# Separate scheduled step for the square root of the row norms, with new schedule weights and a later slot for the final norms

A Trainium2 kernel in raw Bass, reviewed for correctness before it was run.

## The reference

~~~python
import jax, jax.numpy as jnp
from jax import lax
import numpy as np
D_MODEL = 1024
BATCH = 1
SEQ = 512
DEPTH = 2
DEC_BATCH = 8
DEC_SEQ = 1
PAST_LEN = 1024
PAGE_SIZE = 128
N_EVEN = (DEPTH + 1) // 2
N_ODD = DEPTH // 2
D_CONV = D_MODEL // 2
CONV_W = 3
N_HEADS_B = 8
HEAD_DIM_B = (D_MODEL // 2) // N_HEADS_B
D_ATT = N_HEADS_B * HEAD_DIM_B
DILATED_PAIRS = ((128, 1), (512, 4), (2048, 16))
WINDOW_MAX = max(w for w, _ in DILATED_PAIRS)
ATT_BLOCK = 128
NEG_INF = -1e30
POOL_WINDOWS = (2, 4, 8, 16)
POOL_GROUP = D_MODEL // len(POOL_WINDOWS)
POOL_STATE = max(POOL_WINDOWS) - 1
PEER_HEADS = 8
PEER_QDIM = 256
PEER_HALF = PEER_QDIM // 2
N_KEYS = 128
N_EXPERTS = N_KEYS * N_KEYS
PEER_TOPK = 16
PEER_CHUNK = 256
NORM_EPS = 1e-6
kernel_name = 'hybrid_conv_dilated_pool_peer_step'
def rms_norm(x, g):
    x32 = x.astype(jnp.float32)
    r = lax.rsqrt(jnp.mean(x32 * x32, axis=-1, keepdims=True) + NORM_EPS)
    return (x32 * r).astype(x.dtype) * g
def split_projection(h, w_in):
    p = h @ w_in
    cuts = [D_CONV, 2 * D_CONV, 3 * D_CONV, 3 * D_CONV + D_ATT, 3 * D_CONV + 2 * D_ATT]
    return jnp.split(p, cuts, axis=-1)
def gated_short_conv(gate_b, u_hist, conv_w):
    T = gate_b.shape[1]
    y = conv_w[0] * u_hist[:, 0:T]
    for i in range(1, CONV_W):
        y = y + conv_w[i] * u_hist[:, i:i + T]
    return gate_b * y
def to_heads(t):
    return t.reshape(t.shape[0], t.shape[1], N_HEADS_B, HEAD_DIM_B)
def dilated_branch_prompt(q, k, v, window, dil):
    b, S, H, hd = q.shape
    n_back = window // dil
    L = S // dil
    nb = -(-L // ATT_BLOCK)
    pad_end = nb * ATT_BLOCK - L
    def residues(t):
        return t.reshape(b, L, dil, H, hd).transpose(0, 2, 1, 3, 4).reshape(b * dil, L, H, hd)
    qb = jnp.pad(residues(q), ((0, 0), (0, pad_end), (0, 0), (0, 0))).reshape(b * dil, nb, ATT_BLOCK, H, hd)
    def band(t):
        tb = jnp.pad(residues(t), ((0, 0), (ATT_BLOCK, pad_end), (0, 0), (0, 0)))
        tb = tb.reshape(b * dil, nb + 1, ATT_BLOCK, H, hd)
        return jnp.concatenate([tb[:, :-1], tb[:, 1:]], axis=2)
    kb, vb = band(k), band(v)
    s = jnp.einsum('bnqhd,bnkhd->bnhqk', qb, kb)
    qi = jnp.arange(ATT_BLOCK)[:, None]
    ki = jnp.arange(2 * ATT_BLOCK)[None, :]
    dist = qi + ATT_BLOCK - ki
    key_pos = (jnp.arange(nb) * ATT_BLOCK - ATT_BLOCK)[:, None, None] + ki[None]
    mask = ((dist >= 0) & (dist <= n_back))[None] & (key_pos >= 0)
    s = jnp.where(mask[None, :, None], s, NEG_INF)
    m = jnp.max(s, axis=-1, keepdims=True)
    p = jnp.exp(s - m)
    den = jnp.sum(p, axis=-1)
    o = jnp.einsum('bnhqk,bnkhd->bnqhd', p, vb) / den.transpose(0, 1, 3, 2)[..., None]
    lse = (m[..., 0] + jnp.log(den)).transpose(0, 1, 3, 2)
    o = o.reshape(b * dil, nb * ATT_BLOCK, H, hd)[:, :L]
    lse = lse.reshape(b * dil, nb * ATT_BLOCK, H)[:, :L]
    o = o.reshape(b, dil, L, H, hd).transpose(0, 2, 1, 3, 4).reshape(b, S, H, hd)
    lse = lse.reshape(b, dil, L, H).transpose(0, 2, 1, 3).reshape(b, S, H)
    return o, lse
def dilated_branch_sample(q, k_all, v_all, window, dil, wb):
    T = q.shape[1]
    n_back = window // dil
    idx = wb + jnp.arange(T)[:, None] - jnp.arange(n_back + 1)[None, :] * dil
    valid = idx >= 0
    idx = jnp.maximum(idx, 0)
    kg = k_all[:, idx]
    vg = v_all[:, idx]
    s = jnp.einsum('bthd,btjhd->bhtj', q, kg)
    s = jnp.where(valid[None, None], s, NEG_INF)
    m = jnp.max(s, axis=-1, keepdims=True)
    p = jnp.exp(s - m)
    den = jnp.sum(p, axis=-1)
    o = jnp.einsum('bhtj,btjhd->bthd', p, vg) / den.transpose(0, 2, 1)[..., None]
    lse = (m[..., 0] + jnp.log(den)).transpose(0, 2, 1)
    return o, lse
def combine_branches(branches):
    o = jnp.stack([br[0] for br in branches])
    lse = jnp.stack([br[1] for br in branches])
    wts = jax.nn.softmax(lse, axis=0)
    return jnp.sum(wts[..., None] * o, axis=0)
def even_mixer_prompt(h, w_in, conv_w, w_out):
    b, S, _ = h.shape
    gate_b, gate_c, xv, q, k, v = split_projection(h, w_in)
    u_hist = jnp.pad(gate_c * xv, ((0, 0), (CONV_W - 1, 0), (0, 0)))
    y_a = gated_short_conv(gate_b, u_hist, conv_w)
    q, k, v = to_heads(q), to_heads(k), to_heads(v)
    qf = q.astype(jnp.float32) * HEAD_DIM_B ** -0.5
    kf, vf = k.astype(jnp.float32), v.astype(jnp.float32)
    y_b = combine_branches([dilated_branch_prompt(qf, kf, vf, w, d) for w, d in DILATED_PAIRS])
    y_b = y_b.reshape(b, S, D_ATT).astype(h.dtype)
    out = jnp.concatenate([y_a, y_b], axis=-1) @ w_out
    wb = min(WINDOW_MAX, S)
    return out, u_hist[:, -(CONV_W - 1):], k[:, S - wb:], v[:, S - wb:]
def even_mixer_sample(h, conv_state, k_state, v_state, w_in, conv_w, w_out):
    b, T, _ = h.shape
    gate_b, gate_c, xv, q, k, v = split_projection(h, w_in)
    u_hist = jnp.concatenate([conv_state.astype(h.dtype), gate_c * xv], axis=1)
    y_a = gated_short_conv(gate_b, u_hist, conv_w)
    q, k, v = to_heads(q), to_heads(k), to_heads(v)
    wb = k_state.shape[1]
    k_all = jnp.concatenate([k_state.astype(h.dtype), k], axis=1)
    v_all = jnp.concatenate([v_state.astype(h.dtype), v], axis=1)
    qf = q.astype(jnp.float32) * HEAD_DIM_B ** -0.5
    kf, vf = k_all.astype(jnp.float32), v_all.astype(jnp.float32)
    y_b = combine_branches([dilated_branch_sample(qf, kf, vf, w, d, wb) for w, d in DILATED_PAIRS])
    y_b = y_b.reshape(b, T, D_ATT).astype(h.dtype)
    out = jnp.concatenate([y_a, y_b], axis=-1) @ w_out
    return out, u_hist[:, -(CONV_W - 1):], k_all[:, -wb:], v_all[:, -wb:]
def pool_mix(u, pool_w, pool_b, pool_scale, n_out):
    b, L, _ = u.shape
    u32 = u.astype(jnp.float32)
    csum = jnp.concatenate([jnp.zeros_like(u32[:, :1]), jnp.cumsum(u32, axis=1)], axis=1)
    rows = jnp.arange(1, L + 1, dtype=jnp.float32)
    groups = []
    for g, w in enumerate(POOL_WINDOWS):
        c = csum[:, :, g * POOL_GROUP:(g + 1) * POOL_GROUP]
        lagged = jnp.pad(c[:, :L + 1 - w], ((0, 0), (w - 1, 0), (0, 0)))
        mean = (c[:, 1:] - lagged) / jnp.minimum(rows, w)[None, :, None]
        groups.append(mean - u32[:, :, g * POOL_GROUP:(g + 1) * POOL_GROUP])
    y = jnp.stack(groups, axis=2)[:, L - n_out:].astype(u.dtype)
    y = jnp.einsum('btgc,gcd->btgd', y, pool_w) + pool_b
    return y.reshape(b, n_out, D_MODEL) * pool_scale
def peer_ffn(h, wq, subkeys, u_tab, v_tab):
    b, T, D = h.shape
    n = b * T
    chunk = min(PEER_CHUNK, n)
    n_chunks = -(-n // chunk)
    hc = jnp.pad(h.reshape(n, D), ((0, n_chunks * chunk - n), (0, 0))).reshape(n_chunks, chunk, D)
    sk = subkeys.astype(jnp.float32)
    def retrieve(hb):
        q = (hb @ wq).astype(jnp.float32).reshape(chunk, PEER_HEADS, 2, PEER_HALF)
        s = jnp.einsum('nhcd,hckd->nhck', q, sk)
        sv, si = lax.top_k(s, PEER_TOPK)
        cand = (sv[:, :, 0, :, None] + sv[:, :, 1, None, :]).reshape(chunk, PEER_HEADS, PEER_TOPK * PEER_TOPK)
        cs, ci = lax.top_k(cand, PEER_TOPK)
        i1 = jnp.take_along_axis(si[:, :, 0], ci // PEER_TOPK, axis=-1)
        i2 = jnp.take_along_axis(si[:, :, 1], ci % PEER_TOPK, axis=-1)
        expert = i1 * N_KEYS + i2
        g = jax.nn.softmax(cs, axis=-1)
        act = jax.nn.gelu(jnp.einsum('nd,nhkd->nhk', hb, u_tab[expert]).astype(jnp.float32), approximate=False)
        return jnp.einsum('nhk,nhkd->nd', (g * act).astype(hb.dtype), v_tab[expert])
    out = lax.map(retrieve, hc)
    return out.reshape(n_chunks * chunk, D)[:n].reshape(b, T, D)
def setup_inputs(seed: int = 0) -> dict:
    key = jax.random.key(seed)
    ks = jax.random.split(key, 20)
    f32 = jnp.float32
    wb = min(WINDOW_MAX, PAST_LEN)
    def nrm(k, shape, scale):
        return jax.random.normal(k, shape, f32) * scale
    return {
        'x_prompt': nrm(ks[0], (BATCH, SEQ, D_MODEL), 1.0),
        'x_sample': nrm(ks[1], (DEC_BATCH, DEC_SEQ, D_MODEL), 1.0),
        'state_conv': nrm(ks[2], (N_EVEN, DEC_BATCH, CONV_W - 1, D_CONV), 1.0),
        'state_win_k': nrm(ks[3], (N_EVEN, DEC_BATCH, wb, N_HEADS_B, HEAD_DIM_B), 1.0),
        'state_win_v': nrm(ks[4], (N_EVEN, DEC_BATCH, wb, N_HEADS_B, HEAD_DIM_B), 1.0),
        'state_pool': nrm(ks[5], (N_ODD, DEC_BATCH, POOL_STATE, D_MODEL), 1.0),
        'norm_mix': 1.0 + nrm(ks[6], (DEPTH, D_MODEL), 0.1),
        'w_in_ab': nrm(ks[7], (N_EVEN, D_MODEL, 3 * D_CONV + 3 * D_ATT), D_MODEL ** -0.5),
        'conv_w': nrm(ks[8], (N_EVEN, CONV_W, D_CONV), 0.5),
        'w_out_ab': nrm(ks[9], (N_EVEN, D_CONV + D_ATT, D_MODEL), (D_CONV + D_ATT) ** -0.5),
        'pool_w': nrm(ks[10], (N_ODD, len(POOL_WINDOWS), POOL_GROUP, POOL_GROUP), POOL_GROUP ** -0.5),
        'pool_b': nrm(ks[11], (N_ODD, len(POOL_WINDOWS), POOL_GROUP), 0.01),
        'pool_scale': 1.0 + nrm(ks[12], (N_ODD, D_MODEL), 0.1),
        'norm_ffn': 1.0 + nrm(ks[13], (DEPTH, D_MODEL), 0.1),
        'peer_wq': nrm(ks[14], (DEPTH, D_MODEL, PEER_HEADS * PEER_QDIM), D_MODEL ** -0.5),
        'peer_subkeys': nrm(ks[15], (DEPTH, PEER_HEADS, 2, N_KEYS, PEER_HALF), PEER_HALF ** -0.5),
        'peer_u': nrm(ks[16], (DEPTH, N_EXPERTS, D_MODEL), D_MODEL ** -0.5),
        'peer_v': nrm(ks[17], (DEPTH, N_EXPERTS, D_MODEL), 0.2),
        'norm_final': 1.0 + nrm(ks[18], (D_MODEL,), 0.1),
    }
def reference(x_prompt, x_sample, state_conv, state_win_k, state_win_v, state_pool,
              norm_mix, w_in_ab, conv_w, w_out_ab, pool_w, pool_b, pool_scale,
              norm_ffn, peer_wq, peer_subkeys, peer_u, peer_v, norm_final):
    xp, xs = x_prompt, x_sample
    conv_p, conv_s, wk_p, wk_s, wv_p, wv_s, pool_p, pool_s = [], [], [], [], [], [], [], []
    for l in range(DEPTH):
        hp = rms_norm(xp, norm_mix[l])
        hs = rms_norm(xs, norm_mix[l])
        if l % 2 == 0:
            e = l // 2
            op, cp, kp, vp = even_mixer_prompt(hp, w_in_ab[e], conv_w[e], w_out_ab[e])
            osm, cs, ksm, vsm = even_mixer_sample(hs, state_conv[e], state_win_k[e], state_win_v[e],
                                                  w_in_ab[e], conv_w[e], w_out_ab[e])
            conv_p.append(cp); conv_s.append(cs)
            wk_p.append(kp); wk_s.append(ksm)
            wv_p.append(vp); wv_s.append(vsm)
        else:
            o = l // 2
            op = pool_mix(hp, pool_w[o], pool_b[o], pool_scale[o], hp.shape[1])
            pool_p.append(hp[:, -POOL_STATE:])
            hcat = jnp.concatenate([state_pool[o].astype(hs.dtype), hs], axis=1)
            osm = pool_mix(hcat, pool_w[o], pool_b[o], pool_scale[o], hs.shape[1])
            pool_s.append(hcat[:, -POOL_STATE:])
        xp = xp + op
        xs = xs + osm
        xp = xp + peer_ffn(rms_norm(xp, norm_ffn[l]), peer_wq[l], peer_subkeys[l], peer_u[l], peer_v[l])
        xs = xs + peer_ffn(rms_norm(xs, norm_ffn[l]), peer_wq[l], peer_subkeys[l], peer_u[l], peer_v[l])
    y_prompt = rms_norm(xp, norm_final)
    y_sample = rms_norm(xs, norm_final)
    return (y_prompt, y_sample, jnp.stack(conv_p), jnp.stack(conv_s), jnp.stack(wk_p), jnp.stack(wk_s),
            jnp.stack(wv_p), jnp.stack(wv_s), jnp.stack(pool_p), jnp.stack(pool_s))
_drawn_inputs = setup_inputs
def setup_inputs(seed=0):
    import zlib
    import numpy as np
    out = dict(_drawn_inputs(seed))
    spreads = {}
    factors = {'pool_b': 6.141}
    for name, (base, spread) in spreads.items():
        noise = np.random.default_rng([zlib.crc32(name.encode()), seed]).standard_normal(out[name].shape)
        drawn = base * np.exp(spread * noise) if base else spread * noise
        out[name] = __import__('jax').numpy.asarray(drawn.astype(out[name].dtype))
    for name, factor in factors.items():
        out[name] = (out[name] * factor).astype(out[name].dtype)
    return out
~~~

## The kernel before

This version passed the check below.

Parts that the change does not touch are left out, as marked.

~~~python
import concourse.bass as bass
from concourse import mybir
from concourse.alu_op_type import AluOpType as ALU
from contextlib import ExitStack
import math
f32 = mybir.dt.float32
u32 = mybir.dt.uint32
i32 = mybir.dt.int32
ACT = mybir.ActivationFunctionType
AX = mybir.AxisListType
P = 128
D = 1024
KD = D // P
SEQ = 512
T = SEQ // P
B = 8
L = 2
NH = 8
HD = 64
DA = NH * HD
CA = DA // P
PAST = 1024
PH = 8
HC = 2 * PH
NK = 128
NE = NK * NK
TOP = 16
EPS = 1e-6
NEG = -1e30
LOWEST = -3.0e38
POOL_W = (2, 4, 8, 16)
NG = len(POOL_W)
GW = D // NG
PS = max(POOL_W) - 1
WC = P
NW = 3
NW_FIRST = 6
BT = T // 2
BN = BT * P
HT_N = BN + B
NB = 5
ACC_BANKS = (6, 4)
SLOTS = 8
ROW = 2 * D
DVE_LAG = 3
ADD_AT = 3
LEAD = 6
RUN = 3
RUNS = 3
COPIED = 112 * RUN * RUNS
DIAGS = 4
SETS = 4
PAIRS = TOP // 2
LOW = PH * B
OLDER, OLDEST = 96, 32
NKV = 4
NS = 2 * P + 1
TASKS = T * PH + 1
NORMS = ((1, 2, 0), (1, 2, 0), (3, 4), (3, 4), (1, 2), (1, 2), (3, 4, 0), (3, 4, 0), (1,), (2,), (3,), (4,), (0,))
FINAL = 8
GAINS = range(2, FINAL)
GROW = 32
def has_sample(l, b):
    return (l, b) in ((0, 0), (1, 1))
REPEATED = ((1, 0), (1, 1))
OUTPUTS_AT = {9: (0,), 10: (1, 2), 11: (3, 4), 12: (5,), 13: (6,), 14: (7,)}
def whole_pieces(l, b):
    out = []
    e = 4 * l + 2 * b
    def norm(e):
        if e in GAINS:
            out.append((("gain", e), 1.5))
        out.extend([(("squares", e), 2), (("normed", e), 2)])
    def transposed(e):
        for j in range(BT):
            for half in range(2):
                out.append((("hT", e, j, half), 1))
        if has_sample(l, b):
            out.append((("hT", e, "s", 0), 1))
    norm(e)
    if (l, b) == (0, 0):
        transposed(e)
        out.append((("small",), 1))
        for kind in "qk":
            for c in range(CA):
                out.append((("p", b, kind, c), 2.8))
        for c in range(CA):
            out.append((("p", b, "v", c), 2.8))
        for j in range(BT):
            out.append((("kn", b, j), 1))
        out.append((("own",), 1))
        for j in range(BT):
            out.append((("vn", b, j), 1))
        out.append((("vs",), 1))
        for kind in ("attend", -1), ("exp", 0), ("count", 0):
            out.append(((kind[0], b, kind[1]), 1))
        gated = [("p", b, kind, c) for kind in "cxb" for c in range(CA)]
        for m in range(BT * NH + 1):
            out.append((("attend", b, m), 0.9))
            out.append((("exp", b, m + 1), 0.9))
            if m == 8:
                out.append((("scored_sample",), 1))
                out.append((("tails", b), 1))
            if m < 12:
                out.append((gated[m], 2.8))
            out.append((("count", b, m + 1), 0.9))
            if m < 8:
                out.append((("qrep", m), 1))
            elif m == 8:
                out.append((("weighed",), 0))
            else:
                if m == 9:
                    out.append((("weights",), 1))
                for n in OUTPUTS_AT.get(m, ()):
                    out.append((("so", n), 1))
                if m == BT * NH - 1:
                    out.append((("masked",), 1))
                if m == BT * NH:
                    out.append((("gathered",), 1))
        for c in range(KD):
            out.append((("wo", b, c), 2.8))
            if c in (4, KD - 1):
                for j in (*range(BT), "s"):
# ... lines 124 to 150 left out
    else:
# ... lines 152 to 159 left out
        if b == 1:
            out.extend([(("pl", b, BT, 0), 2), (("pl", b, BT, 1), 2)])
        out.append((("mixed", b), 2))
    if b == 0:
# ... lines 164 to 169 left out
    for hc in range(0, together, 2):
        out.extend([(("q", l, b, hc + 1), 2.8), (("sc", l, b, hc), 0.2), (("sc", l, b, hc + 1), 0.2),
                    (("q", l, b, hc + 2), 2.8)])
    for hc in range(together, HC):
        if hc == 4 and (l, b) in REPEATED:
            out.append((("rep", b), 1.5))
        if hc + 1 < HC:
            out.append((("q", l, b, hc + 1), 2.8))
        out.append((("sc", l, b, hc), 0.2))
    out.append((("scored", l, b), 1))
    return out
def pieces(l, b):
    out = []
    for piece, n in whole_pieces(l, b):
        if piece[0] in ("p", "wo", "q"):
            out.append((("half", *piece), n / 2))
            n /= 2
        out.append((piece, n))
    return out
EARLY = 4
def opening():
    todo = pieces(0, 0)
    n = [piece for piece, _ in todo].index(("sc", 0, 0, EARLY - 1)) + 1
    return [piece for piece, _ in todo[:n]], todo[n:]
AHEAD = TOP // 2
HALF = TOP // 2
def searched_at(task):
    return (task - 1) * TOP - AHEAD
def agenda():
    found = {}
    def spread(todo, start, end):
        scale = (end - start) / sum(n for _, n in todo)
        at = float(start)
        for piece, n in todo:
            found.setdefault(math.floor(at), []).append(piece)
            at += n * scale
    spread(opening()[1], -LEAD, 2.5 * TOP)
    for l, b, start, queries, end in ((0, 1, 2.5 * TOP, 12.8 * TOP, 19.8 * TOP), (1, 0, 20 * TOP, 28 * TOP, 33.8 * TOP),
                                      (1, 1, 34 * TOP, 44 * TOP, 51 * TOP)):
        todo = pieces(l, b)
        n = [piece for piece, _ in todo].index(("q", l, b, 0))
        spread(todo[:n], start, queries)
        spread(todo[n:], queries, end)
    for at, todo in found.items():
        for piece in todo:
            if piece[0] == "sc":
                l, b, hc = piece[1:]
                assert at + DVE_LAG < searched_at(l * TASKS + b * BT * PH + hc // 2), piece
    return found
AGENDA = agenda()
def closing():
    found = {}
    for t in range(T):
        task = min(TASKS + (t + 1) * PH + 1, L * TASKS - 1)
        found[task, 8] = [("squares", FINAL + t)]
        found[task, 12] = [("normed", FINAL + t)]
    return found
CLOSING = closing()
def is_sample(tau):
    return tau % TASKS == T * PH
def steps(tau):
    return PAIRS if is_sample(tau) else TOP
def first(tau):
    return tau * TOP - tau // TASKS * (TOP - PAIRS)
def places(tau, k):
    n = TOP // steps(tau)
    return range(k * n, (k + 1) * n)
def jobs_of(piece):
    kind = piece[0]
    if kind in ("hT", "p", "v", "kn", "vn", "vs", "wo", "wt", "skT", "pp", "pps", "pl", "q", "sc"):
        return [piece]
    if kind == "small":
        return [("conv_state",), ("conv_w",)]
    if kind == "own":
        return [("kns",), ("qns",)]
    if kind == "tails":
        return [("us",)] if piece[1] == 0 else [("utail",)]
    if kind == "attend":
        b, m = piece[1:]
        out = []
        if m + 1 < BT * NH:
            out.append(("s", b, m + 1))
        if 0 <= m < BT * NH:
            out.append(("pT", b, m))
        if m >= 1 and (m - 1) % NH == NH - 1:
            out.append(("yT", b, (m - 1) // NH))
        return out
    if kind == "qrep":
        return [piece]
    if kind in ("rep", "gain"):
        return [(kind, piece[1], half) for half in range(2)]
    if kind == "scored_sample":
        return [("ssT",)]
    if kind == "weights":
        return [("spT",)]
    return []
def all_pieces():
    return [piece for l in range(L) for b in range(2) for piece, _ in pieces(l, b)]
def chunk_list():
    return [piece for piece in all_pieces() if piece[0] in ("p", "v", "wo", "q")]
def chunk_homes():
    chunks = chunk_list()
    cut = chunks.index(("q", 0, 0, 0))
    last, homes, after = {}, [], {}
    for n in range(len(chunks)):
        usable = range(NW_FIRST if n < cut else NW)
        home = min(usable, key=lambda b: last.get(b, b - NW_FIRST))
        if home in last:
            after[last[home]] = n
# ... lines 279 to 291 left out
def build(nc, x_prompt, x_sample, state_conv, state_win_k, state_win_v, state_pool, norm_mix, w_in_ab,
# ... lines 293 to 295 left out
    JOBS = psum_jobs()
    ctx = ExitStack()
    with ctx:
        def sb(name, shape, dt=f32):
            return ctx.enter_context(nc.sbuf_tensor(name, shape, dt))
        def sem(name):
            return ctx.enter_context(nc.semaphore(name))
        X = sb("X", [P, T + 1, D])
        H = sb("H", [P, (T + 1) * D])
        Hv = H[:, :].rearrange("p (s d) -> p s d", d=D)
        HT = sb("HT", [P, KD, HT_N])
        SC = sb("SC", [P, T * HC * NK + 2 * NK])
        RING = sb("RING", [P, SLOTS * ROW])
        WCH = sb("WCH", [P, NW, KD, WC])
        KT = sb("KT", [P, CA, SEQ])
        VN = sb("VN", [P, T, DA])
        YT = sb("YT", [P, KD, HT_N])
        SKT = sb("SKT", [P, HC, NK])
        G = sb("G", [P, D])
        ident = sb("ident", [P, P])
        COUNT = sb("COUNT", [P, T, P])
        MASKED = sb("MASKED", [P, T, P])
        POOL_CUR = sb("POOL_CUR", [P, NG, P])
        POOL_PREV = sb("POOL_PREV", [P, NG, P])
        POOL_FIRST = sb("POOL_FIRST", [P, NG, P])
        POOL_STATE_M = sb("POOL_STATE_M", [P, NG, B])
        POOL_NEW_M = sb("POOL_NEW_M", [P, NG, B])
# ... lines 323 to 339 left out
        W = sb("W", [P, 4 * 2 * NK])
# ... lines 341 to 362 left out
        KV = 2 * DA
# ... lines 364 to 373 left out
        SPT = SPT_all.rearrange("p (t n) -> p t n", t=2)[:, :, 0:B * B * NH].rearrange("p t (b n) -> p t b n", b=B)
# ... lines 375 to 402 left out
        UW = BN + 2
# ... lines 404 to 408 left out
        Y = SC[:, o:o + 2 * DA].rearrange("p (a n) -> p a n", a=2)
        S = H[:, 3 * D:4 * D].rearrange("p (a n) -> p a n", a=2)
        PT = H[:, 4 * D:5 * D].rearrange("p (a n) -> p a n", a=2)
# ... lines 412 to 429 left out
        POOL_STEPS = 8 + 5 * NG
# ... lines 431 to 433 left out
        SP_ = SC[:, o:o + NS]
        o += NS
        assert o <= T * HC * NK
        CHUNKS = chunk_list()
        HOMES, AFTER = chunk_homes()
        PSUM = ctx.enter_context(nc.psum_tensor("PSUM", [P, 8, 512], f32))
# ... lines 440 to 499 left out
        def wait_emptied(eng, name):
            b, use = JOBS[name]
            eng.wait_ge(bank_emptied[b], use + 1)
        def task(l, i, h):
            return l * TASKS + i * PH + h
        def sample_task(l):
            return l * TASKS + T * PH
        def unit(l, n):
            return l * (T + 1) + n
# ... lines 509 to 520 left out
        def _(sp):
# ... lines 522 to 537 left out
            def load_norm(e):
                if e:
                    sp.wait_ge(rows_normed, rows_by(e - 1))
                src = norm_final.unsqueeze(0) if e == FINAL else (norm_ffn if e % 2 else norm_mix)[e // 4:e // 4 + 1, :]
                if e in GAINS:
                    sp.dma_start(G[GROW:GROW + 1, :], src).then_inc(g_loaded, 16)
                else:
                    sp.dma_start(G[:], src.to_broadcast([P, D])).then_inc(g_loaded, 16)
            def load_kv(n):
# ... lines 547 to 555 left out
                sp.dma_start(kv[OLDER:P, a, 1, :], cache[0, b, 0:PAST - 4 * P, :].rearrange("(r s) n -> r s n", s=16)[:, 0, :]).then_inc(kv_loaded[a], 16)
            def front(piece):
                kind = piece[0]
                if piece in CHUNKS and CHUNKS.index(piece) in AFTER:
                    wait_full(sp, piece)
                    load_chunk(AFTER[CHUNKS.index(piece)])
                if kind == "normed":
                    load_norm(piece[1] + 1)
                if kind == "v" and piece[2] == CA - 1:
# ... lines 565 to 603 left out
                if kind == "sc" and has_sample(*piece[1:3]) and piece[3] % 2 == 1:
                    h = piece[3] // 2
                    wait_emptied(sp, piece)
                    for at in (0, LOW):
                        sp.dma_start(sc64[at + h * B:at + (h + 1) * B, :], sc_s[0:B, h % 2, :, :].rearrange("p c k -> p (c k)")).then_inc(sample_moved[h % 2], 16)
                if piece == ("squares", 4):
                    wait_emptied(sp, ("yT", 1, BT - 1))
                    wait_full(sp, ("q", 0, 1, HC - 1))
# ... lines 612 to 615 left out
                    sp.dma_start(pbias, pool_b.rearrange("o g n -> o (g n)").to_broadcast([P, D])).then_inc(pool_loaded, 16)
                if piece == ("squares", 6):
                    wait_full(sp, ("q", 1, 0, HC - 1))
                    sp.dma_start(pstate[0:B * PS, :], state_pool[0].rearrange("b j n -> (b j) n")).then_inc(state_loaded, 16)
                if piece == ("normed", 6):
                    sp.dma_start(pool_prompt[0, 0, :, :], Hv[P - PS:P, T, :]).then_inc(pool_stored, 16)
                    sp.dma_start(pool_sample[0, :, PS - 1, :], Hv[0:B, 0, :]).then_inc(pool_stored, 16)
# ... lines 623 to 631 left out
            for piece in all_pieces():
                front(piece)
            for t in range(T):
                sp.wait_ge(rows_normed, rows_by(FINAL + t))
                store(y_prompt[0, t * P:(t + 1) * P, :], Hv[:, t + 1, :])
            sp.wait_ge(rows_normed, rows_by(FINAL + T))
            store(y_sample.rearrange("b s d -> (b s) d"), Hv[0:B, 0, :])
            sp.wait_ge(stored, stores[0])
# ... lines 640 to 646 left out
        def _(pool):
# ... lines 648 to 698 left out
            pool.wait_ge(ring_cleared, 1)
            for tau in range(L * TASKS):
                pool.wait_ge(idx_ready, tau + 1)
                for k in range(steps(tau)):
                    gather(tau, k)
        @block.tensor
        def _(pe):
# ... lines 706 to 860 left out
            def repeat_rows(l):
                if l == 0:
                    pe.wait_ge(repeat_ready, 1)
                    pe.wait_ge(dot_done, first(task(0, BT + 1, 0)))
                for half in range(2):
                    out = open_bank(("rep", l, half))
                    close_bank(nc.tensor.matmul(out[:, :], repeat, Hv[0:B, 0, half * 512:(half + 1) * 512],
                                                start=True, stop=True), ("rep", l, half))
            def front(piece):
                opens = piece[0] == "half"
                piece = piece[1:] if opens else piece
# ... lines 872 to 998 left out
            def wait_accumulator(n):
# ... lines 1000 to 1002 left out
                elif n:
                    pe.wait_ge(acc_added, min(n, max(n - 1, 1)))
            def front_at(tau, k):
                for place in places(tau, k):
                    for piece in AGENDA.get(tau * TOP + place, ()):
                        front(piece)
            pe.wait_ge(pool_consts, 2)
            for piece in opening()[0]:
                front(piece)
            for at in range(-LEAD, 0):
                for piece in AGENDA.get(at, ()):
                    front(piece)
            for l in range(L):
                for i in range(T):
                    n = unit(l, i)
                    wait_accumulator(n)
                    for h in range(PH):
                        for k in range(TOP):
                            accumulate(n, task(l, i, h), k, P, h == 0, h == PH - 1)
                            front_at(task(l, i, h), k)
                n = unit(l, T)
                wait_accumulator(n)
                for k in range(PAIRS):
                    accumulate(n, sample_task(l), k, B, True, True)
                    front_at(sample_task(l), k)
            assert len(opened) == len(JOBS)
        @block.scalar
        def _(act):
            def copy_out(name, out, src, scale=1.0):
                wait_full(act, name)
                emptied(nc.scalar.activation(out, src, ACT.Copy, scale=scale), name)
            def wide(name, n=4, width=P):
                return bank(name)[:, 0:n * width].rearrange("p (c n) -> p c n", c=n)
            def two_tiles(piece, n=P):
                return bank(piece)[:, 0:BT * n].rearrange("p (t n) -> p t n", t=BT)
            def attend(b, m):
                n = BT * NH
                if m >= 1:
                    w = (b * BT + (m - 1) // NH + 1) * P
                    if m >= 3:
                        act.wait_ge(y_done, b * n + m - 2)
                    copy_out(("pT", b, m - 1), PT[:, (m - 1) % 2, 0:w], bank(("pT", b, m - 1))[:, 0:w])
                if (m >= 2 and (m - 2) % NH == NH - 1) or m == n:
                    j = (m - 2) // NH
                    copy_out(("yT", b, j), YT[:, CA:2 * CA, j * P:(j + 1) * P], wide(("yT", b, j)))
            def exponentials(b, m):
                w = (b * BT + m // NH + 1) * P
                act.wait_ge(max_ready, b * BT * NH + m + 1)
                nc.scalar.activation(S[:, m % 2, 0:w], S[:, m % 2, 0:w], ACT.Exp,
                                     bias=negm[:, m % 2:m % 2 + 1]).then_inc(exp_ready, 1)
            def front(piece):
                kind = piece[0]
                if kind == "squares":
                    act.wait_ge(squares_ready, piece[1] + 1)
                    nc.scalar.activation(rstd[:], ss[:], ACT.Sqrt).then_inc(root_ready, 1)
                if kind == "hT":
                    e, j, half = piece[1:]
                    if j == "s":
                        copy_out(piece, HT[:, :, BN:HT_N], wide(piece, KD, B))
                    else:
                        copy_out(piece, HT[:, 4 * half:4 * half + 4, j * P:(j + 1) * P], wide(piece))
                if kind == "skT":
                    copy_out(piece, SKT[:, 4 * piece[2]:4 * piece[2] + 4, :], wide(piece))
                if kind == "p" and piece[2] in "cqk":
                    b, k, c = piece[1:]
                    big, small, scale = {"c": (uT[:, c, 2:UW], c_s, 1.0), "q": (qT[:, c, :], qT_s, HD ** -0.5),
                                         "k": (KT[:, c, b * BN:(b + 1) * BN], kT_s, 1.0)}[k]
                    wait_full(act, piece)
                    last = nc.scalar.activation(big, bank(piece)[:, 0:BN], ACT.Copy, scale=scale)
                    if b == 0:
                        last = nc.scalar.activation(small[:, c, :], bank(piece)[:, BN:HT_N], ACT.Copy, scale=scale)
                    emptied(last, piece)
                if kind == "v":
                    b, c = piece[1:]
                    cols = slice(c * P, (c + 1) * P)
                    copy_out(piece, VN[:, b * BT:(b + 1) * BT, cols], two_tiles(piece))
                if kind == "p" and piece[2] == "v":
                    copy_out(piece, vT[:, piece[3], :], bank(piece)[:, 0:HT_N])
                if kind == "vn":
                    copy_out(piece, VN[:, piece[2], :], bank(piece))
                if kind == "vs":
                    copy_out(piece, v_s[0:B, :], bank(piece)[0:B, :])
                if kind == "wo":
                    w = HT_N if piece[1] == 0 else BN
                    copy_out(piece, HT[:, piece[2], 0:w], bank(piece)[:, 0:w])
                if kind == "kn":
                    t = piece[1] * BT + piece[2]
                    copy_out(piece, Y[:, t % 2, :], bank(piece))
                if kind == "own":
                    copy_out(("kns",), k_s[0:B, :], bank(("kns",))[0:B, :])
                    copy_out(("qns",), q_s[0:B, :], bank(("qns",))[0:B, :])
                if piece == ("tails", 0):
                    copy_out(("us",), unew[0:B, :], bank(("us",))[0:B, :])
                if piece == ("tails", 1):
                    copy_out(("utail",), utail[0:2, :], bank(("utail",))[0:2, :])
                if kind == "attend":
                    attend(*piece[1:])
                if kind == "exp" and piece[2] < BT * NH:
                    exponentials(*piece[1:])
                if kind == "scored_sample":
                    act.wait_ge(smax_ready, 1)
                    nc.scalar.activation(SP_[0:B * NH, :], bank(("ssT",))[0:B * NH, 0:NS], ACT.Exp,
                                         bias=snegm[0:B * NH, 0:1]).then_inc(sexp_ready, 1)
# ... lines 1106 to 1115 left out
                    for half in range(2):
                        name = ("rep", piece[1], half)
                        copy_out(name, hrep[piece[1]][:, half * 512:(half + 1) * 512], bank(name))
                if kind == "q":
                    l, b, hc = piece[1:]
                    if hc >= 2:
                        wait_full(act, ("sc", l, b, hc - 2))
                    w = HT_N if has_sample(l, b) else BN
                    copy_out(piece, qp[:, hc % 2, 0:w], bank(piece)[:, 0:w])
            def gates(par, tau):
                act.wait_ge(cs_ready, tau + 1)
                nc.scalar.activation(ex[:, par, :], cs[:, par, :], ACT.Exp, bias=ncs[:, par:par + 1],
                                     accum_out=exsum[:, par:par + 1]).then_inc(gates_exp, 1)
            chained = [0]
            def chain(ins):
                chained[0] += 1
                ins.then_inc(act_chain, 1)
                act.wait_ge(act_chain, chained[0])
            def diagonal(tau, k):
                use, st = first(tau) + k, tau % SETS
                column = slice(k, k + 1)
                selector, n = (sel_b[:], B) if is_sample(tau) else (ident[:], P)
                weight = pex[:, column] if is_sample(tau) else ex[:, st, column]
                if k == 0:
                    act.wait_ge(weights_ready, tau + 1)
                act.wait_ge(dot_done, use + 1)
                chain(nc.scalar.activation(act_h[:, st, column], dots[:, st, column], ACT.Gelu))
                chain(nc.scalar.activation(gate[:, st, column], act_h[:, st, column], ACT.Copy, scale=weight))
                if use >= DIAGS:
                    act.wait_ge(v_freed, use - DIAGS + 1)
                nc.scalar.activation(diag[:, use % DIAGS, 0:n], selector, ACT.Copy,
                                     scale=gate[:, st, column]).then_inc(diag_ready, 1)
            def between(tau, place):
                if place == 2 and tau + 1 < L * TASKS:
                    gates((tau + 1) % SETS, tau + 1)
                for piece in CLOSING.get((tau, place), ()):
                    front(piece)
                for piece in AGENDA.get(tau * TOP + place - 1, ()):
                    front(piece)
            for piece in opening()[0]:
                front(piece)
            gates(0, 0)
            for at in range(-LEAD, -1):
                for piece in AGENDA.get(at, ()):
                    front(piece)
            for tau in range(L * TASKS):
                for k in range(steps(tau)):
                    diagonal(tau, k)
                    for place in places(tau, k):
                        between(tau, place)
            front(("squares", FINAL + T))
        @block.vector
        def _(dve):
            chain = {"n": 0}
            def step(ins):
                chain["n"] += 1
                ins.then_inc(dve_chain, 1)
                dve.wait_ge(dve_chain, chain["n"])
            V = nc.vector
            def squares(e):
                for s in NORMS[e]:
                    n = P if s else B
                    chain["n"] += 1
                    V.tensor_tensor_reduce(out=Hv[0:n, s, :], in0=X[0:n, s, :], in1=X[0:n, s, :], scale=1.0,
                                           scalar=0.0, op0=ALU.mult, op1=ALU.add,
                                           accum_out=ss[0:n, s:s + 1]).then_inc(dve_chain, 1)
                dve.wait_ge(dve_chain, chain["n"])
                V.tensor_scalar(ss[:], ss[:], 1.0 / D, EPS, ALU.mult, ALU.add).then_inc(squares_ready, 1)
            def normed_rows(e):
                dve.wait_ge(root_ready, e + 1)
                step(V.reciprocal(rstd[:], rstd[:]))
                if e in GAINS:
                    for half in range(2):
                        wait_emptied(dve, ("gain", e, half))
                else:
                    dve.wait_ge(g_loaded, 16 * (min(e, FINAL) + 1))
                for s in NORMS[e]:
                    n = P if s else B
                    V.scalar_tensor_tensor(out=Hv[0:n, s, :], in0=X[0:n, s, :], scalar=rstd[0:n, s:s + 1],
                                           in1=G[0:n, :], op0=ALU.mult, op1=ALU.mult).then_inc(rows_normed, 1)
            V.memset(X[:, 0, :], 0.0).then_inc(consts, 1)
            dve.wait_ge(consts, 1)
            step(V.memset(ones_row, 1.0))
            step(V.memset(ss[:], 1.0))
            step(V.memset(ones[:], 1.0))
            step(V.memset(sc64[:], 0.0))
            dve.wait_ge(x_loaded, 16 * (BT + 1))
            squares(0)
            normed_rows(0)
            dve.wait_ge(pool_consts, 2)
            V.tensor_copy(sel[0:B, :, :], ident[0:B, 0:B].unsqueeze(2).to_broadcast([B, B, P])).then_inc(sel_ready, 1)
            step(V.tensor_reduce(sel_b[:], ident[:].rearrange("p (h b) -> p b h", b=B),
                                 AX.X, ALU.add))
            step(V.tensor_reduce(by_sample, ident[0:B * NH, 0:B * NH].rearrange("p (b h) -> p b h", b=B),
                                 AX.X, ALU.add))
            def attention_consts():
                dve.wait_ge(pool_consts, 5)
                t0 = S[:, 0, :].rearrange("p (a b) -> p a b", a=T)
                t1 = S[:, 1, :].rearrange("p (a b) -> p a b", a=T)
                t2 = PT[:, 0, :].rearrange("p (a b) -> p a b", a=T)
                ti = PT[:, 1, :].rearrange("p (a b) -> p a b", a=T).bitcast(i32)
# ... lines 1217 to 1233 left out
            def pool_matrix(g):
                w = POOL_W[g]
                dve.wait_ge(pool_consts, POOL_STEPS)
                step(V.tensor_scalar(window, tplus1, float(w), None, ALU.min))
                step(V.reciprocal(window, window))
                step(V.tensor_tensor(POOL_FIRST[:, g, :], POOL_CUR[:, g, :], window, ALU.mult))
# ... lines 1240 to 1245 left out
            def sample_placed(l):
                for n in range(2):
                    dve.wait_ge(sample_moved[n], 16 * PH * (l + 1))
            def conv_consts():
                wait_full(dve, ("conv_state",))
# ... lines 1251 to 1343 left out
            def sample_maximum():
                R = B * NH
# ... lines 1346 to 1348 left out
            def sample_probs():
                R = B * NH
# ... lines 1351 to 1357 left out
            def sample_weights():
                R = B * NH
# ... lines 1360 to 1397 left out
            def key_scores(l, b, hc):
# ... lines 1399 to 1403 left out
                if has_sample(l, b):
                    if h >= 2 or l:
                        dve.wait_ge(sample_moved[h % 2], 32 * (PH // 2 * l + h // 2))
                    last = V.tensor_copy(sc_s[0:B, h % 2, hc % 2, :], bank(piece)[0:B, BN:BN + NK])
                emptied(last, piece)
            def front(piece):
                kind = piece[0]
                if kind == "squares":
                    if piece[1] == 2:
                        dve.wait_ge(x2_loaded, 16 * BT)
                    if piece[1] == 3:
                        dve.wait_ge(tail_stored, 16)
                    if piece[1] == 7:
                        dve.wait_ge(pool_stored, 32)
                    if piece[1] >= FINAL:
                        dve.wait_ge(acc_added, unit(1, piece[1] - FINAL) + 1)
                    squares(piece[1])
                if kind == "normed":
                    normed_rows(piece[1])
                if kind == "small":
# ... lines 1424 to 1516 left out
                                       accum_out=dots[:, tau % SETS, k:k + 1]).then_inc(dot_done, 1)
            def pairs(ap, low):
                return ap.rearrange("p (j two) -> p j two", two=2)[0:LOW, :, 0] if low else \
                    ap.rearrange("p (j two) -> p j two", two=2)[LOW:P, :, 1]
            def weigh(tau):
                st = tau % SETS
                total = rsum[:, tau % 2:tau % 2 + 1]
                dve.wait_ge(gates_exp, tau + 1)
                step(V.reciprocal(total, exsum[:, st:st + 1]))
                if is_sample(tau):
                    V.tensor_scalar(pex[0:LOW, :], pairs(ex[:, st, :], True), total[0:LOW, :], None, ALU.mult)
                    last = V.tensor_scalar(pex[LOW:P, :], pairs(ex[:, st, :], False), total[LOW:P, :], None, ALU.mult)
                else:
                    last = V.tensor_scalar(ex[:, st, :], ex[:, st, :], total, None, ALU.mult)
                last.then_inc(weights_ready, 1)
            Xf = X[:, :, :].rearrange("p s d -> p (s d)")
            def add_unit(n):
                l, i = divmod(n, T + 1)
                tau, at, m = (sample_task(l), 0, B) if i == T else (task(l, i, PH - 1), (i + 1) * D, P)
                dve.wait_ge(v_freed, first(tau) + steps(tau))
                for half in range(2):
                    out = Xf[0:m, at + half * 512:at + half * 512 + 512]
                    last = V.tensor_tensor(out, PSUM[0:m, accumulator(n) + half, :], out, ALU.add)
                last.then_inc(acc_added, 1)
            NT = 2 * NK
            def search_step(at):
                n, part = divmod(at, TOP)
                l, place = divmod(n, TASKS)
                if n >= L * TASKS:
                    return
                if part == 0:
                    if place == T * PH:
                        sample_placed(l)
                    elif place % (BT * PH) < PH:
                        h = place % PH
                        wait_emptied(dve, ("sc", l, place // (BT * PH), 2 * h))
                if part == 3 and place < T * PH and place % (BT * PH) < PH:
                    wait_emptied(dve, ("sc", l, place // (BT * PH), 2 * (place % PH) + 1))
                search(part, SC[:, place * NT:(place + 1) * NT], n % SETS, l * NE, place == T * PH)
            def between(tau, k):
                l, place = divmod(tau, TASKS)
                if k == ADD_AT and tau and place % PH == 0:
                    add_unit(unit(l, place // PH) - 1)
                if k == 10 and tau + 1 < L * TASKS:
                    weigh(tau + 1)
                search_step((tau + 1) * TOP + k + AHEAD)
                for piece in AGENDA.get(tau * TOP + k - DVE_LAG, ()):
                    front(piece)
                for piece in CLOSING.get((tau, k), ()):
                    front(piece)
            for piece in opening()[0][2:]:
                front(piece)
                if piece == ("sc", 0, 0, 0):
                    for at in range(3):
                        search_step(at)
                if piece == ("sc", 0, 0, 1):
                    for j in range(4):
                        wait_emptied(dve, ("skT", 0, j))
                    dve.wait_ge(own_stored, 48)
                    dve.sem_inc(ring_cleared, 1)
                    for at in range(3, TOP):
                        search_step(at)
            for at in range(TOP, TOP + AHEAD):
                search_step(at)
            weigh(0)
            for at in range(-LEAD, -DVE_LAG):
                for piece in AGENDA.get(at, ()):
                    front(piece)
            for l in range(L):
                for i in range(T):
                    for h in range(PH):
                        for k in range(TOP):
                            product(task(l, i, h), Hv[:, i + 1, :], k)
                            between(task(l, i, h), k)
                tau = sample_task(l)
                for half in range(2):
                    wait_emptied(dve, ("rep", l, half))
                for k in range(PAIRS):
                    product(tau, hrep[l], k)
                    for place in places(tau, k):
                        between(tau, place)
            add_unit(unit(1, T))
            dve.wait_ge(acc_added, unit(1, T + 1))
            squares(FINAL + T)
            normed_rows(FINAL + T)
_INS = ["x_prompt", "x_sample", "state_conv", "state_win_k", "state_win_v", "state_pool", "norm_mix", "w_in_ab",
        "conv_w", "w_out_ab", "pool_w", "pool_b", "pool_scale", "norm_ffn", "peer_wq", "peer_subkeys", "peer_uv",
        "norm_final"]
_OUTS = [("y_prompt", (1, SEQ, D)), ("y_sample", (B, 1, D)), ("conv_prompt", (1, 1, 2, DA)),
         ("conv_sample", (1, B, 2, DA)), ("win_k_prompt", (1, SEQ, DA)), ("win_k_sample", (1, B, PAST, DA)),
         ("win_v_prompt", (1, SEQ, DA)), ("win_v_sample", (1, B, PAST, DA)),
         ("pool_prompt", (1, 1, PS, D)), ("pool_sample", (1, B, PS, D))]
def kernel(**inputs):
    import numpy as _np
    import concourse.bacc as _bacc
    from concourse.bass_utils import run_bass_kernel_spmd as _run
    nc = _bacc.Bacc("TRN2", target_bir_lowering=False, num_devices=1, dynamic_dma_scratch_size=8192)
    arrays, args = {}, []
    for name in _INS:
        if name == "peer_uv":
            a = _np.concatenate([inputs["peer_u"], inputs["peer_v"]], axis=-1)
# ... lines 1618 to 1628 left out
        args.append(nc.dram_tensor(f"in_{name}", a.shape, mybir.dt.from_np(a.dtype), kind="ExternalInput").ap())
    for name, shape in _OUTS:
        args.append(nc.dram_tensor(f"out_{name}", shape, f32, kind="ExternalOutput").ap())
# ... lines 1632 to 1640 left out
~~~

## The change

The row norm was scheduled as two pieces, and ScalarE took its Sqrt at the slot of "squares", so it stood waiting for a VectorE sum that is issued a few steps later. The change adds a piece "root" that carries only the Sqrt, a weighted distance after "squares" and before "normed". ScalarE then reaches the Sqrt when the sums should already be there and keeps building diagonals meanwhile. The final norms get their own "root" place and the first three of them move two tasks later, so that they still follow the longer layer-1 norms.

~~~diff
--- before.py
+++ after.py
@@ -69,9 +69,9 @@
     e = 4 * l + 2 * b
     def norm(e):
         if e in GAINS:
             out.append((("gain", e), 1.5))
-        out.extend([(("squares", e), 2), (("normed", e), 2)])
+        out.extend([(("squares", e), 6), (("root", e), 2), (("normed", e), 2)])
     def transposed(e):
         for j in range(BT):
             for half in range(2):
                 out.append((("hT", e, j, half), 1))
@@ -219,10 +219,11 @@
 AGENDA = agenda()
 def closing():
     found = {}
     for t in range(T):
-        task = min(TASKS + (t + 1) * PH + 1, L * TASKS - 1)
+        task = min(TASKS + (t + 1) * PH + 3, L * TASKS - 1)
         found[task, 8] = [("squares", FINAL + t)]
+        found[task, 11] = [("root", FINAL + t)]
         found[task, 12] = [("normed", FINAL + t)]
     return found
 CLOSING = closing()
 def is_sample(tau):
@@ -1051,9 +1052,9 @@
                 nc.scalar.activation(S[:, m % 2, 0:w], S[:, m % 2, 0:w], ACT.Exp,
                                      bias=negm[:, m % 2:m % 2 + 1]).then_inc(exp_ready, 1)
             def front(piece):
                 kind = piece[0]
-                if kind == "squares":
+                if kind == "root":
                     act.wait_ge(squares_ready, piece[1] + 1)
                     nc.scalar.activation(rstd[:], ss[:], ACT.Sqrt).then_inc(root_ready, 1)
                 if kind == "hT":
                     e, j, half = piece[1:]
@@ -1162,9 +1163,9 @@
                 for k in range(steps(tau)):
                     diagonal(tau, k)
                     for place in places(tau, k):
                         between(tau, place)
-            front(("squares", FINAL + T))
+            front(("root", FINAL + T))
         @block.vector
         def _(dve):
             chain = {"n": 0}
             def step(ins):
@@ -1563,9 +1564,9 @@
                 for piece in AGENDA.get(tau * TOP + k - DVE_LAG, ()):
                     front(piece)
                 for piece in CLOSING.get((tau, k), ()):
                     front(piece)
-            for piece in opening()[0][2:]:
+            for piece in opening()[0][3:]:
                 front(piece)
                 if piece == ("sc", 0, 0, 0):
                     for at in range(3):
                         search_step(at)
~~~

## The check

The check is the build for the chip, then a run in the instruction-level simulator with its race detector on. The run must end, and the outputs must be finite and agree with the reference within bounds. The ways it can end:

A. it passes
B. a data race: two accesses to the same memory (SBUF, PSUM or DRAM) that nothing orders, a PSUM bank conflict among them
C. a semaphore race: a wait that different increments can meet, or an increment or clear that is not ordered with a wait and can change what the wait sees
D. deadlock or hang: instructions wait on each other for ever, whether the build finds the cycle, the simulator stops, or the run times out
E. NaN or inf turns up in an output or on the way
F. wrong values: finite, but they differ from the reference by more than the check allows
G. a read of memory that was never written or still holds another tile's data, or an access out of bounds
H. the build refuses the kernel: no space, an operand or instruction that the hardware rules do not allow, or a check of the builder such as low-precision accumulation
I. the chip stops the program with an error

## The review, before the run

**Pairing of squares, root and normed.** ScalarE runs one Sqrt per "root" and waits `squares_ready, piece[1] + 1`. VectorE increments `squares_ready` once per `squares(e)`, and `normed_rows` waits `root_ready, e + 1`.
- `norm(e)` emits the three in order. The odd norms 3, 5 and 7 must come through it too, since `normed_rows` waits for `("gain", e, half)` for every e in 2..7, and norm 1 likely does as well.
- `CLOSING` supplies roots 8 to 11, and `front(("root", FINAL + T))` supplies 12. That is thirteen roots for thirteen squares.
- No "squares" branch remains on ScalarE, so no Sqrt runs twice.

**Opening.** VectorE calls `squares(0)` and `normed_rows(0)` by hand and must skip those pieces. Norm 0 has no gain piece, so the list begins squares, root, normed, and `[3:]` is the right cut.

**`ss` and `rstd`.** Both are single buffers, and the gap between squares and normed grows from 2 to 8 weight units.
- VectorE rewrites `ss` only in the next `squares`, after `normed_rows` has waited for the root that read it.
- ScalarE rewrites `rstd` only after the next `squares_ready`, which VectorE issues behind the previous norm's reads.
- Products, search steps and gates in the gap touch neither buffer in the code shown.

**Closing against the agenda (least trusted).** Norm 8 must follow norm 7 on both engines, or the counts name the wrong norm.
- Everything before `("q", 1, 1, 0)` is spread below 44·16 = 704. VectorE therefore finishes norm 7 before step 707, and ScalarE takes root 7 before 705.
- Closing tasks are now 44, 52, 60 and min(68, 65) = 65. Squares 8 falls at 44·16 + 8 = 712 and root 8 at 715, both after norm 7. The old place, 680, lay inside the stretched part; the shift of two tasks closes this.
- `add_unit` for rows 1 to 4 runs at tasks 41, 49, 57 and 65, k = 3, before each closing squares. `acc_added` is waited for as well.
- In sample task 65, places 8, 11 and 12 fall in steps 4, 5 and 6, so root lies between squares and normed.

**Deadlock.** A slot s runs at step s on TensorE, s+1 on ScalarE and s+3 on VectorE.
- Root at r needs squares at s ≤ r, which is VectorE step s+3. Eight ring slots let VectorE run that far ahead of TensorE.
- Normed at n needs ScalarE step r+1 ≤ n+1. Its dot product is already issued, and four diagonal buffers cover TensorE's lag.
- `gates` at place 2 could block ScalarE before a root. VectorE would have to hang on that root before producing `cs_ready`, which requires a very late search part. That code is hidden, but the attention pieces already exercise the same crossing.
- At unit 1, TensorE waits for `acc_added` before step 128. VectorE reaches step 131 needing only ScalarE slots up to 127.

**Moved slots.** The twelve extra weight units per group lie before query 0, so `todo[n:]` and every asserted "sc" slot keep their places. `spread` preserves piece order. "root" creates no PSUM job or weight chunk, so `JOBS`, `HOMES` and `AFTER` are unchanged.

**H and X reuse.** Squares writes its product into `Hv`.
- Row 1 is overwritten at 712, after its layer-1 products end at task 40. Norm 7 and `rep` use rows 3, 4 and 0.
- Squares 6 starts after 544, behind the sample product that consumed the layer-0 `rep`; the last layer-0 add is at 33·16 + 3 = 531.
- No `add_unit` changes a row between its squares and its normed.

**G and stores.** `load_norm(8)` waits for norm 7's rows, and closing norms wait `g_loaded` at 16·9. Output stores wait on `rows_by(FINAL + t)`, so the later closing only delays them.

**Numerics and build rules.** The same instructions run on the same operands. Repeated scaling of unused `ss` columns stays positive, as before. No buffer is added.

What remains is hidden code that might depend on the old relative times; the visible guards are semaphores and sequence order.

Chances: A 0.87, B 0.03, C 0.01, D 0.06, E 0.005, F 0.015, G 0.005, H 0.005, I 0.00.

Forecast: A

## The result

The version passed the check. It also gave the right result on a Trainium2 chip.

## An earlier try

An earlier version of this change failed with a data race:

~~~text
RaceCondition: Single-core race (core 0)
WRITE(ss) without proper synchronization with prior op READ(ss) which is Activation instruction #2300, but this WRITE is only synchronized with Activation instructions through #2286.
Prior Instruction I-16161 : ACT Activation wait:S[squares_ready]>=8 out=[dt.float32@rstd_set:[[5, 128], [1, 5]]] in=[dt.float32@ss_set:[[5, 128], [1, 5]], 0, 1, 0] func=ActivationFunctionType.Sqrt  update:S[root_ready]++1
Current Instruction I-23711 : DVE TENSOR_TENSOR_REDUCE wait:S[acc_added]>=6 out=[dt.float32@H_set+1024:[[5120, 128], [1, 1024]], dt.float32@ss_set+1:[[5, 128], [1, 1]]] in=[dt.float32@X_set+1024:[[5120, 128], [1, 1024]], dt.float32@X_set+1024:[[5120, 128], [1, 1024]], 0, 1] isa_opcode=174 verify=True op_name=TENSOR_TENSOR_REDUCE rd1_en=True subdim=0 shape=CustomDveShape.TTSS imm2=0.0 row=1 perf_max=0 stateful=False 
~~~

From that version to this one:

~~~diff
--- before.py
+++ after.py
@@ -214,19 +214,19 @@
         for piece in todo:
             if piece[0] == "sc":
                 l, b, hc = piece[1:]
                 assert at + DVE_LAG < searched_at(l * TASKS + b * BT * PH + hc // 2), piece
     return found
 AGENDA = agenda()
 def closing():
     found = {}
     for t in range(T):
-        task = min(TASKS + (t + 1) * PH + 1, L * TASKS - 1)
+        task = min(TASKS + (t + 1) * PH + 3, L * TASKS - 1)
         found[task, 8] = [("squares", FINAL + t)]
         found[task, 11] = [("root", FINAL + t)]
         found[task, 12] = [("normed", FINAL + t)]
     return found
 CLOSING = closing()
 def is_sample(tau):
     return tau % TASKS == T * PH
 def steps(tau):
     return PAIRS if is_sample(tau) else TOP
~~~

## Which parts matter

Each of these was run through the same check:

- the change without its part at lines 73 to 73 (from `out.extend([(("squares", e), 2), (("normed", e), 2)])`) of the kernel before: deadlocked ("DeadlockException: Deadlock detected! / simulate(): machine quiescent with 53 timeline(s) still parked — deadlock: /   core 0 I-10797: parked on SemWait { wait: SyncWait { sync_type: semaphore, id: 100, ant_name: Some("bank_full0"), wait_mode: sem_ge_imm, wait_value: Some(1), wait_reg: None }, receive_overhead_ns: 8 }")
- the change without its part at lines 223 to 225 (from `task = min(TASKS + (t + 1) * PH + 1, L * TASKS - 1)`) of the kernel before: failed with a data race ("RaceCondition: Single-core race (core 0) / WRITE(ss) without proper synchronization with prior op READ(ss) which is Activation instruction #2300, but this WRITE is only synchronized with Activation instructions through #2286. / Prior Instruction I-16161 : ACT Activation wait:S[squares_ready]>=8 out=[dt.float32@rstd_set:[[5, 128], [1, 5]]] in=[dt.float32@ss_set:[[5, 128], [1, 5]], 0, 1, 0] func=ActivationFunctionType.Sqrt  update:S[root_ready]++1")
- the change without its part at lines 1055 to 1055 (from `if kind == "squares":`) of the kernel before: deadlocked ("DeadlockException: Deadlock detected! / simulate(): machine quiescent with 6 timeline(s) still parked — deadlock: /   core 0 I-25779: parked on SemWait { wait: SyncWait { sync_type: semaphore, id: 142, ant_name: Some("root_ready"), wait_mode: sem_ge_imm, wait_value: Some(13), wait_reg: None }, receive_overhead_ns: 7 }")

## Why

The riskiest place is the seam between norm 7, which comes from the agenda, and norm 8, which comes from `CLOSING`. Both use the single buffers `ss` and `rstd`. Norm 7 needs only rows 3, 4 and 0 and norm 8 only row 1. The Sqrt still reads all of `ss[:]`, and `squares` rescales all of it with `V.tensor_scalar(ss[:], ss[:], 1.0 / D, EPS, ...)`. Disjoint rows therefore give no protection.

What orders the two is VectorE's program order. `normed_rows(7)` runs `dve.wait_ge(root_ready, e + 1)`, which is 8. Any `squares` placed after it is behind the Sqrt that read `ss`. This wait guards the seam only if the closing piece really comes after "normed" of norm 7.

In the passing version, the pieces before `("q", 1, 1, 0)` lie in slots below 44·16 = 704. VectorE runs a slot three steps later, so below step 707. The first closing task is 33 + 8 + 3 = 44, and its squares runs at 44·16 + 8 = 712. ScalarE runs slots one step later, below 705, and takes root 8 at 715. Both engines finish norm 7 first.

The earlier try kept `+ 1`, with the root entry in place. Squares 8 then ran at 42·16 + 8 = 680. The reported read is the Sqrt that waits `squares_ready` 8, the root of norm 7. The reported write is a `ss` column 1 reduction that waits `acc_added` 6, which is squares 8, since unit(1, 0) + 1 = 6. Squares 7 had come before squares 8 on VectorE, because otherwise the Sqrt could not have run first. The wait for root 7 had not, because otherwise the two would be ordered. So "normed" of norm 7 fell behind step 680. The only difference between that try and this version is `+ 3`, so this shift decides it. Leaving out lines 223 to 225 gave the same race, but it also drops the closing root entries, so it separates less.

The second place is the count of roots. Eight come from `norm(e)`, four from `CLOSING` and one from `front(("root", FINAL + T))`, against thirteen waits.

- Without the part at line 1055, ScalarE takes Sqrt at "squares", so the twelve scheduled ones still run and the last call does nothing. The run stopped on `root_ready` with value 13, which is VectorE's last `normed_rows`.
- Without the part at line 73, norms 0 to 7 get no root. In code order, VectorE runs `squares(0)` and then waits in `normed_rows(0)` for `root_ready` 1. ScalarE passes the squares and normed pieces without an instruction and goes on to the "hT" copy, which waits for a filled bank. The printed wait on `bank_full0` for 1 fits this. Its engine is not named, and TensorE's side is in lines left out.

The third place is `opening()[0][3:]`. The first three pieces are squares, root and normed, and VectorE has already done its part of them by hand. With `[2:]` the list would start at normed, so `normed_rows(0)` would take the reciprocal of `rstd` again and rewrite `Hv` with the wrong scale. Not run.

The pass also shows that the new ScalarE wait closes no cycle in the simulator. The evidence does not settle whether the change saves time: no timing is printed. Nor does it show whether a smaller shift than two tasks would have been enough.

## On a chip

This version also gave the right result on a Trainium2 chip, so the simulator's pass and the chip agree for the inputs run. The time on the chip is left open and nothing shown measures it; the Trainium skill's "ScalarE: Activation LUTs" says functions in different table sets cost a table load at every switch, and the change moves Sqrts to other slots among the Gelu and Exp work.

## The review in hindsight

The forecast was right. The deciding step was placing the closing norms on the same scale as the agenda: norm 7 done before VectorE step 707, squares 8 at 712, and "The old place, 680, lay inside the stretched part; the shift of two tasks closes this." The earlier try confirms it, since with `+ 1` the write at 680 raced with the Sqrt of norm 7.

One gap lies in the consequence it named: "or the counts name the wrong norm". In the earlier try, squares 7 still preceded squares 8. Squares 8 slipped between squares 7 and the wait for root 7, so `ss` itself was raced on. The review's own line on `ss`, that it is rewritten "after `normed_rows` has waited for the root that read it", holds only when that order does. The two points belonged together. The full-width operands `rstd[:], ss[:]` show that different row columns do not help.

Its pairing count of thirteen roots was borne out by the run that stopped at `root_ready` 13.

## What to carry to other kernels

When weights in a computed schedule are stretched, check every fixed slot that is not computed from them: convert both to the same step on each engine, with its lag, and confirm that the order survives. A single buffer guarded by "the next writer comes after the previous reader's wait" has that guard only while that program order holds, and an instruction that reads the whole buffer conflicts with a write to a column it does not need. When one scheduled piece is split in two, count the new piece at every place that emits or calls it, the hand-written first and last ones included.
